# A change to a kernel

A Trainium2 kernel in Tile. Each change is traced through the code before it is run; then its result is given, and at the end why.

## The inputs

From the reference program:

~~~python
D_MODEL = 1024
BATCH = 1
SEQ = 1024
DEPTH = 2
GRID_W = 64
CTX_LEN = 256
Q_BLOCK = 128
ROPE_THETA = 10000.0
EPS = 1e-6
N_MOD = 6
MLA_HEADS = 8
MLA_NOPE = 64
MLA_ROPE = 32
MLA_V = 64
MLA_Q_RANK = 384
MLA_KV_RANK = 256
POOL_WINDOWS = (2, 4, 8, 16)
POOL_WIDTH = 512
POOL_GROUP = POOL_WIDTH // len(POOL_WINDOWS)
MIX0_IN = MLA_Q_RANK + MLA_KV_RANK + MLA_ROPE + POOL_WIDTH
MIX0_OUT = MLA_HEADS * MLA_V + POOL_WIDTH
GQA_HEADS = 8
GQA_KV_HEADS = 2
GQA_HEAD_DIM = 128
GQA_GROUP = GQA_HEADS // GQA_KV_HEADS
GQA_Q_W = GQA_HEADS * GQA_HEAD_DIM
GQA_KV_W = GQA_KV_HEADS * GQA_HEAD_DIM
D_FF = 2816
CONV_W = 3
N_EVEN = (DEPTH + 1) // 2
N_ODD = DEPTH // 2
kernel_name = 'hybrid_mla_pool_gqa_convffn_dit'
_drawn_inputs = setup_inputs
def setup_inputs(seed: int = 0) -> dict:
    key = jax.random.key(seed)
    ks = iter(jax.random.split(key, 32))
    D = D_MODEL
    def normal(shape, scale=1.0):
        return jax.random.normal(next(ks), shape, jnp.float32) * scale
    def gain(shape):
        return 1.0 + 0.05 * normal(shape)
    return {
        'x': normal((BATCH, SEQ, D)),
        'c': normal((BATCH, D)),
        'ctx': normal((BATCH, CTX_LEN, D)),
        'c_ctx': normal((D,)),
        'w_mod': normal((DEPTH, D, N_MOD * D), D ** -0.5),
        'b_mod': normal((DEPTH, N_MOD * D), 0.02),
        'mix0_w_in': normal((N_EVEN, D, MIX0_IN), D ** -0.5),
        'mla_g_q': gain((N_EVEN, MLA_Q_RANK)),
        'mla_w_uq': normal((N_EVEN, MLA_Q_RANK, MLA_HEADS * (MLA_NOPE + MLA_ROPE)), MLA_Q_RANK ** -0.5),
        'mla_g_kv': gain((N_EVEN, MLA_KV_RANK)),
        'mla_w_uk': normal((N_EVEN, MLA_KV_RANK, MLA_HEADS * MLA_NOPE), MLA_KV_RANK ** -0.5),
        'mla_w_uv': normal((N_EVEN, MLA_KV_RANK, MLA_HEADS * MLA_V), MLA_KV_RANK ** -0.5),
        'pool_w': normal((N_EVEN, len(POOL_WINDOWS), POOL_GROUP, POOL_GROUP), POOL_GROUP ** -0.5),
        'pool_scale': gain((N_EVEN, POOL_WIDTH)),
        'mix0_w_out': normal((N_EVEN, MIX0_OUT, D), MIX0_OUT ** -0.5),
        'gqa_w_in': normal((N_ODD, D, GQA_Q_W + 2 * GQA_KV_W), D ** -0.5),
        'gqa_g_q': gain((N_ODD, GQA_HEAD_DIM)),
        'gqa_g_k': gain((N_ODD, GQA_HEAD_DIM)),
        'gqa_w_out': normal((N_ODD, GQA_Q_W, D), GQA_Q_W ** -0.5),
        'ffn_w_up': normal((DEPTH, D, 2 * D_FF), D ** -0.5),
        'ffn_conv_w': normal((DEPTH, CONV_W, D_FF), CONV_W ** -0.5),
        'ffn_conv_b': normal((DEPTH, D_FF), 0.02),
        'ffn_w_down': normal((DEPTH, D_FF, D), D_FF ** -0.5),
        'g_final': gain((D,)),
    }
def setup_inputs(seed=0):
    import zlib
    import numpy as np
    out = dict(_drawn_inputs(seed))
    spreads = {}
    factors = {'ctx': 3.414,
     'mla_g_q': 8.0,
     'mla_g_kv': 5.288,
     'gqa_g_q': 8.0,
     'gqa_g_k': 8.0,
     'ffn_conv_b': 5.111}
    for name, (base, spread) in spreads.items():
        noise = np.random.default_rng([zlib.crc32(name.encode()), seed]).standard_normal(out[name].shape)
        drawn = base * np.exp(spread * noise) if base else spread * noise
        out[name] = __import__('jax').numpy.asarray(drawn.astype(out[name].dtype))
    for name, factor in factors.items():
        out[name] = (out[name] * factor).astype(out[name].dtype)
    return out
~~~

## The kernel

This version passes the check below. Parts that the changes do not touch are left out, as marked.

~~~python
from itertools import cycle, repeat
import numpy as np
import concourse.bass as bass
import concourse.tile as tile
from concourse import mybir
F32 = mybir.dt.float32
F32R = mybir.dt.float32r
BF16 = mybir.dt.bfloat16
AF = mybir.ActivationFunctionType
ALU = mybir.AluOpType
AX = mybir.AxisListType
PSUM = bass.MemoryType.PSUM
# ... lines 13 to 34 left out
def backbone(tc, a):
    nc = tc.nc
    V, S, P, PE, dma = nc.vector, nc.scalar, nc.gpsimd, nc.tensor, nc.sync
    live = []
    def pool(name, bufs, side, space=None):
# ... lines 40 to 71 left out
    def wload(src, n=1024, p=None, tag="w", bufs=2, halves=True):
# ... lines 73 to 75 left out
        def split(act=False, later=False, small=None):
            hi, lo = [p.tile([128, 1024], F32R, name=f"w{z}", tag=tag + z if halves else tag, bufs=bufs) for z in "hl"]
            if small is not None:
                small += small_split(hi, lo, raw, n)
                return hi, lo
            def low(eng=V):
                eng.tensor_sub(lo[:, :n], raw[:, :n], f32(hi[:, :n]))
                return hi, lo
            if act:
                S.copy(hi[:, :n], raw[:, :n])
            else:
                P.tensor_scalar(out=hi[:, :n], in0=raw[:, :n], scalar1=1.0, scalar2=0.0, op0=ALU.mult, op1=ALU.add)
            return low if later else low()
        return split
# ... lines 90 to 116 left out
    def newton(v, ss, n, width, tmp, dst):
# ... lines 118 to 121 left out
        def rest():
            V.tensor_mul(ln, dst, dst)
            V.scalar_tensor_tensor(out=v, in0=ln, scalar=-0.5, in1=v, op0=ALU.mult, op1=ALU.mult)
            V.scalar_tensor_tensor(out=dst, in0=v, scalar=1.5, in1=dst, op0=ALU.add, op1=ALU.mult)
        return rest
    def add_squares(xs, n, tmp, eng=None, acc=None):
        for j, x in enumerate(xs):
# ... lines 129 to 131 left out
            else:
                sq = tmp("y", n)
                S.activation(sq, x, AF.Square)
                (eng or (V if j >= len(xs) - 2 else P)).tensor_add(acc, acc, sq)
        return acc
    def squares(xs, n, tmp, eng=None, acc=None):
# ... lines 138 to 142 left out
    def total(sq, n, psb):
        _, hi, lo = sq
# ... lines 145 to 148 left out
    def rms_of(sq, n, width, tmp, psb, dst):
        newton(sq[0], total(sq, n, psb), n, width, tmp, dst)()
# ... lines 151 to 160 left out
    def modulate1(k, x, r, n, m, first, tmp, dst, pool=True, tag=None):
# ... lines 162 to 206 left out
    def mod_cols(l, n, k, whos, wm=None, spare="y"):
        i = n * 8 + k
        wm = wm or mod_load(l, n, k)
        for j, w in enumerate(whos):
            if j == len(whos) - 1:
                out = wm
            else:
                out = tmp.p.tile([128, D], BF16, name="junk", tag=spare, bufs=tmp.bufs[spare])
# ... lines 215 to 225 left out
        c0, n = CH[c]
# ... lines 227 to 260 left out
    tmp = Tmp(xp, x=2, y=2, z=2, hi=2, lo=2, r=2, mrow=1)
# ... lines 262 to 267 left out
    def split(mt):
        if mt in win and callable(win[mt]):
            win[mt] = win[mt](mt not in (4, 5, 6))
# ... lines 271 to 277 left out
        c0, n = CH[c]
# ... lines 279 to 292 left out
        c0, n = CH[c]
# ... lines 294 to 363 left out
    sq = squares(xin[0], 512, tmp, V)
    t0 = mod_rows(g00)
    r = tmp("r", 512)
    rms_of(sq, 512, D, tmp, psb, r)
# ... lines 368 to 372 left out
    split(4)
    split(5)
# ... lines 375 to 392 left out
    split(6)
# ... lines 394 to 421 left out
    tmp = Tmp(tp, x=3, y=2, hi=2, lo=2, r=1)
# ... lines 423 to 432 left out
    class LowRank:
        def __init__(self, mts, width, gcol, c):
            self.mts, self.width, self.gcol, self.c, self.n = mts, width, gcol, c, CH[c][1]
            self.xs = [raw_of(mt, c) for mt in mts]
            self.sq = squares(self.xs, self.n, tmp, V)
        def sum(self):
            self.ss = total(self.sq, self.n, psb)
        def root(self):
            self.r = tmp("r", self.n)
            self.rest = newton(self.sq[0], self.ss, self.n, self.width, tmp, self.r)
        def apply(self):
            self.rest()
# ... lines 445 to 450 left out
    def rope_eo(e, o, c, dst, rows, keep, eng=P):
        c0, n = CH[c]
# ... lines 453 to 463 left out
        def rest():
            ps = [[t[:rows] for t in tmp.pair(n)] for _ in res]
            for r, (hi, _) in zip(res, ps):
                S.copy(hi, r)
            for i, (r, (hi, lo)) in enumerate(zip(res, ps)):
                V.tensor_sub(lo, r, f32(hi))
                dma.dma_start(dst(i, 0), f32(hi[:keep]))
                dma.dma_start(dst(i, 1), f32(lo[:keep]))
        return rest
# ... lines 473 to 484 left out
        def out(self, c):
            c0, n = CH[c]
            sc = cols[:, PSC + self.g : PSC + self.g + 1]
            hi, lo = tmp.pair(n)
            S.activation(hi, self.b[c], AF.Identity, scale=sc)
            V.scalar_tensor_tensor(out=lo, in0=self.b[c], scalar=sc, in1=f32(hi), op0=ALU.mult, op1=ALU.subtract)
            dma.dma_start(d_po[self.g, 0, :, c0 : c0 + n], f32(hi))
            dma.dma_start(d_po[self.g, 1, :, c0 : c0 + n], f32(lo))
# ... lines 493 to 517 left out
    def window(mt):
# ... lines 519 to 531 left out
        def rest():
            for s0, n in ((PADL, NLAT), (PADC, NCTX)):
                V.tensor_mul(cur[:, s0 : s0 + 8], cur[:, s0 : s0 + 8], edge[:, mt, 0:8])
                V.tensor_mul(cur[:, s0 + n - 8 : s0 + n], cur[:, s0 + n - 8 : s0 + n], edge[:, mt, 8:16])
                V.scalar_tensor_tensor(
                    out=prow[:, s0 : s0 + n], in0=cur[:, s0 : s0 + n], scalar=1.0 / wd, in1=prow[:, s0 : s0 + n],
                    op0=ALU.mult, op1=ALU.subtract,
                )
        return rest
# ... lines 541 to 565 left out
    split(7)
# ... lines 567 to 572 left out
    k0.root()
    split(8)
# ... lines 575 to 579 left out
    k2.root()
# ... lines 581 to 584 left out
    k1.root()
# ... lines 586 to 589 left out
    split(9)
# ... lines 591 to 598 left out
    q0.root()
# ... lines 600 to 605 left out
    q2.root()
    q1.sum()
    b2 = mm_part(9, 2)
    split(3)
    q2.apply()
    q1.root()
# ... lines 612 to 623 left out
        c0, n = CH[c]
# ... lines 625 to 632 left out
    split(2)
# ... lines 634 to 658 left out
    split(1)
# ... lines 660 to 677 left out
    split(0)
# ... lines 679 to 750 left out
    class Attn:
# ... lines 752 to 756 left out
        def slot(self, scores=None):
# ... lines 758 to 776 left out
        def flush(self):
            while self.exps or self.early or self.units or self.late:
                self.slot()
# ... lines 780 to 896 left out
    at = Attn(ap, psS, lambda name: ap.tile([128, 512], F32R, name=name, tag=name, bufs=LATE + 1), prob)
# ... lines 898 to 909 left out
        c0, n = CH[c]
# ... lines 911 to 915 left out
    class Out:
# ... lines 917 to 923 left out
        def split(self, i, act=False, **kw):
            if i < len(self.jobs):
                self.w[i] = self.w[i](act, **kw)
# ... lines 927 to 938 left out
    for h in range(8):
        j, i = h // 2, h % 2
        if i == 0:
# ... lines 942 to 945 left out
            else:
                out0.load(0)
                at.fill += [lambda: None] * 4
                out0.split(0, small=at.fill)
        elif j < 3:
            at.fill += qk(j + 1, lambda: at.bank("T"))
        else:
            out0.load(1)
            out0.split(1, small=at.fill)
# ... lines 955 to 980 left out
    at.flush()
# ... lines 982 to 999 left out
        c0, n = CH[c]
# ... lines 1001 to 1022 left out
    tmp = Tmp(np_, x=3, y=2, z=1, hi=1, lo=1)
    H = {}
    KS = (0, 2, 1, 4, 3, 6, 5, 7)
    class Norm:
# ... lines 1027 to 1029 left out
        def add(self, eng=None, tile_of=None, lag=False):
            x = xs_of(self.c)[self.i]
            self.flush()
# ... lines 1033 to 1035 left out
            else:
                sq = (tile_of or tmp)("y", self.n)
                S.activation(sq, x, AF.Square)
                self.late.append(lambda e=eng or (V if self.i > 5 else P): e.tensor_add(self.acc, self.acc, sq))
                if not lag:
                    self.flush()
            self.i += 1
        def flush(self):
            while self.late:
                self.late.pop()()
        def split(self):
            self.flush()
            self.sq = (self.acc,) + tmp.pair(self.n)
            S.copy(self.sq[1], self.acc)
            V.tensor_sub(self.sq[2], self.acc, f32(self.sq[1]))
        def total(self):
            self.ss = total(self.sq, self.n, psb)
        def root(self):
            self.r = tmp("r", self.n)
            self.rest = newton(self.acc, self.ss, self.n, D, tmp, self.r)
# ... lines 1056 to 1060 left out
        def quick(self):
            s = {f"{x}{k}": f for k in range(8) for x, f in zip("abc", self.mod(k, k in (1, 3)))}
            for x in "a1 a0 b0 a2 c0 b2 a4 c2 b1 b4 a6 c4 c1 a3 b6 a5 c6 b5 a7 c5 b7 b3 c7 c3".split():
# ... lines 1064 to 1086 left out
    def ffn(l, chunks, mods, start, finish):
# ... lines 1088 to 1109 left out
        for f in range(NF):
# ... lines 1111 to 1165 left out
            if f == NF - 1:
                finish(gate, upper, conv, mix, lambda: down(f), product, lambda _, n: fp.tile([128, 1284], F32, name="sq", tag="g", bufs=2)[:, :n])
# ... lines 1168 to 1191 left out
    def windows(o, ends):
        def window(i, pair=None, *fs):
            if i < 15:
                o.split(i + 1, True, later=True)
# ... lines 1196 to 1213 left out
    def start0(gate, upper, conv, mix, down, load, up, mods, wm_tile, *_):
        o = out0
        n0, n2, n1 = [Norm(0, c, 3) for c in (0, 2, 1)]
# ... lines 1217 to 1228 left out
        for i in range(8):
            if i == 0:
                o.split(2, True)
                o.load(3)
                o.product(2)
            if i > 2:
                o.product(i)
                o.split(i + 1, True)
                o.load(i + 2)
            if i == 1:
                o.split(3, True)
# ... lines 1240 to 1249 left out
        n0.split()
# ... lines 1251 to 1255 left out
        n0.root()
        n2.split()
# ... lines 1258 to 1262 left out
        n0.rest()
        n2.root()
        ends.append(n2.rest)
# ... lines 1266 to 1283 left out
        n1.split()
        n2.mods(pool=False, ks=(6, 7))
# ... lines 1286 to 1288 left out
        n1.root()
        gate(2)
        upper(0)
        n1.rest()
# ... lines 1293 to 1307 left out
    def finish0(gate, upper, conv, mix, down, product, spare):
# ... lines 1309 to 1312 left out
        n0, n2, n1 = norms[0], norms[2], norms[1]
# ... lines 1314 to 1334 left out
        n0.split()
# ... lines 1336 to 1344 left out
        n0.root()
# ... lines 1346 to 1348 left out
        n0.rest()
# ... lines 1350 to 1352 left out
        n2.split()
# ... lines 1354 to 1372 left out
        c0, n = CH[c]
# ... lines 1374 to 1385 left out
        c0 = CH[c][0]
# ... lines 1387 to 1402 left out
    def split(eng=P):
        i = wnext.pop(0)
        win[i] = win[i](True, True)(eng)
        getw()
# ... lines 1407 to 1411 left out
    class Key:
        def __init__(self, g, c, b):
            self.g, self.c, self.b, self.n = g, c, b, CH[c][1]
            self.sq = squares([b], self.n, tmp)
        def stat(self):
            n = self.n
            ss, self.r = total(self.sq, n, psb), tmp("r", n)
            self.newton = newton(self.sq[0], ss, n, 128, tmp, self.r)
# ... lines 1420 to 1423 left out
        def rest(self):
            c0, n = CH[self.c]
            t = self.t
            self.newton()
            if self.c < 2:
                V.tensor_mul(t, t, self.r)
            else:
                V.scalar_tensor_tensor(out=t, in0=self.b, scalar=cols[:, G1K : G1K + 1], in1=self.r, op0=ALU.mult, op1=ALU.mult)
            S.copy(k1[self.g][0][:, c0 : c0 + n], t)
# ... lines 1433 to 1437 left out
    class Query:
        def __init__(self, h, c, b):
            self.h, self.c, self.b = h, c, b
            sq, (hi, lo) = tmp("y", 512), tmp.pair(512)
            S.activation(sq, b, AF.Square)
            S.copy(hi, sq)
            V.tensor_sub(lo, sq, f32(hi))
            self.sq = hi, lo
        def stat(self):
# ... lines 1447 to 1450 left out
            for z, x in enumerate(self.sq):
# ... lines 1452 to 1456 left out
        def rest(self):
            if self.h % 4 == 3:
                self.newton()
# ... lines 1460 to 1488 left out
    n2, n1 = norms[2], norms[1]
    bv = {}
    pending, old, later, due = [], None, [], 0
    def splits():
        nonlocal due
        for _ in range(due):
            split()
        due = 0
    def step(between=lambda: None):
# ... lines 1498 to 1501 left out
        if old:
            old.rest()
# ... lines 1504 to 1510 left out
    n2.root()
    n2.rest()
# ... lines 1513 to 1517 left out
    split(V)
    keep_values(range(4), bv)
    n1.split()
    split()
    jobs = [(8, 2), (9, 0), (9, 2), (0, 0), (8, 1), (9, 1)] + [(0, 1)] + [(h, c) for h in range(1, 8) for c in (0, 1)]
    for now, (mt, c) in enumerate(jobs):
# ... lines 1524 to 1533 left out
        if now == 0:
            keep_values((8, 9), bv)
            n1.total()
            n1.root()
            n1.rest()
# ... lines 1539 to 1554 left out
    old.rest()
# ... lines 1556 to 1562 left out
    at = Attn(ap, psS, half, lambda: ap.tile([128, T], F32, name="p", tag="p", bufs=5))
# ... lines 1564 to 1579 left out
    for h in range(8):
        g = h // 4
        for q0 in (0, 256, 512, 768):
            if q0 == 512:
                if h < 7:
                    at.fill += qsplit(h + 1)
                else:
                    out1.load(0)
                    out1.load(1)
                    out1.split(0, True)
# ... lines 1590 to 1606 left out
    at.flush()
    close_psS()
    close_ap()
    close_vp()
    close_keep()
    ps, close_ps = pool("pse", 1, None, PSUM)
    def start1(gate, upper, conv, mix, down, load, up, mods, wm_tile, load_ahead, ahead):
        o = out1
        n0, n1 = Norm(1, 0, 3), Norm(1, 1, 3)
        ends = []
        window = windows(o, ends)
        for i in range(8):
            o.product(i)
            o.split(i + 1, True)
            o.load(i + 2)
            o.update(i, 0)
            n0.add()
        n0.split()
        o.some(8, 1, psb, 0, 4)
        n0.total()
        o.some(8, 1, psb, 4, 4)
        window(8)
        n0.root()
        o.product(9)
        window(9, None, n1.add)
        n0.rest()
        last = lambda: n1.add(V)
        for i in range(10, 15):
            o.product(i)
            window(i, (n0, 2 * i - 20) if i < 14 else None, n1.add if i < 14 else last)
            if i > 12:
                load(0, i - 13)
        o.product(15)
        up(0, 0)
        window(15, None, last)
        gate(0, range(6))
        o.update(15, 1)
        last()
        n1.split()
        gate(0, range(6, 8))
        load_ahead()
        n1.total()
        up(0, 1)
        n1.root()
        upper(0)
        n1.rest()
        up(1, 0)
        load(1, 1)
        n1.quick()
        ahead(0)
        gate(1, n1.QUICK)
        mix(0)
        upper(1)
        down()
        up(1, 1)
        mix(1)
        regions[-1].__exit__(None, None, None)
    def psb(name="b"):
        return ps.tile([128, 512], F32, name=name, tag="b", bufs=8)
    np_, close_n = pool("n2", 1, "right")
    tmp = Tmp(np_, x=3, y=2, z=1, hi=2, lo=2, r=2)
    def finish1(gate, upper, conv, mix, down, product, spare):
        regions.append(tc.manual_schedule(engines=ENGINES))
        regions[-1].__enter__()
        down()
        gate(0)
        gate(1)
        conv(0)
        upper(0)
        upper(1)
        mix(0)
        conv(1)
        mix(1)
        tables("natural_log_exp_and_others", False)
        class Piece:
            def __init__(self, c0, n, pool):
                self.c0, self.n, self.pool, self.acc, self.late = c0, n, pool, tmp("x", n), []
                self.xs = [x[:, c0 : c0 + n] for x in xl]
            def step(self, d):
                product(None, d, self.c0, self.n)()
                self.flush()
# ... lines 1688 to 1694 stand in the diff
                while self.late:
                    self.late.pop()()
            def split(self):
                self.flush()
                self.hi, self.lo = tmp.pair(self.n)
# ... lines 1700 to 1706 stand in the diff
                if k % 2 == 0:
                    V.scalar_tensor_tensor(out=x, in0=x, scalar=g, in1=self.r, op0=ALU.mult, op1=ALU.mult)
                else:
                    S.activation(x, x, AF.Copy, scale=g)
                    P.tensor_mul(x, x, self.r)
                dma.dma_start(a["y"][k, :, self.c0 : self.c0 + self.n], x)
        p, q, r = Piece(0, 512, ()), Piece(512, 256, range(1, 7)), Piece(768, 256, range(1, 7))
        for d in range(8):
            p.step(d)
# ... lines 1716 to 1743 stand in the diff
    ffn(1, (0, 1), (), start1, finish1)
    while live:
        live.pop().__exit__(None, None, None)
def _tiles(w):
    k, m = w.shape
    return w.reshape(k // 128, 128, m // 128, 128).transpose(2, 1, 0, 3).reshape(m // 128, 128, k)
def _columns(v):
    return v.reshape(-1, 128).T
def _rope(dim):
    rows = NLAT // GRID_W
    r = np.repeat(np.arange(rows, dtype=np.float32), GRID_W)
    c = np.tile(np.arange(GRID_W, dtype=np.float32), rows)
    nf = dim // 4
    freq = np.float32(10000.0) ** (-np.arange(nf, dtype=np.float32) / np.float32(nf))
    ang = np.concatenate([r[:, None] * freq, c[:, None] * freq], axis=-1)
    return np.cos(ang).T, np.sin(ang).T
def layout(i):
    i = {k: np.asarray(v) for k, v in i.items()}
    r = {}
    r["xl"] = i["x"][0].T.reshape(8, 128, NLAT)
    r["xc"] = i["ctx"][0].T.reshape(8, 128, NCTX).transpose(1, 0, 2)
    r["cvec"] = np.stack([i["c"][0], i["c_ctx"]])
    r["ccol"] = r["cvec"].reshape(2, 8, 128).transpose(2, 1, 0)
    r["wmodn"] = i["w_mod"][0][:, : 2 * D].reshape(8, 128, 2, 2, 512).transpose(2, 3, 0, 1, 4)
    r["wmodg"] = i["w_mod"][0][:, 2 * D : 3 * D].reshape(1, 8, 128, D)
    r["wmod"] = i["w_mod"].transpose(0, 2, 1).reshape(2, 48, 128, D)
    r["bmod"] = i["b_mod"].reshape(2, 48, 128).transpose(2, 0, 1)
    w = i["mix0_w_in"][0]
    kr = w[:, 640:672]
    e, o = kr[:, 0::2], kr[:, 1::2]
    quad = [e, e, o, o]
    r["win0"] = _tiles(np.concatenate([w[:, 672:], w[:, 384:640], w[:, :384]] + quad + quad, axis=1))
    uq = i["mla_w_uq"][0].reshape(384, 8, 96)
    nope = _tiles(uq[:, :, :64].reshape(384, 512))
    uk = _tiles(i["mla_w_uk"][0])
    r["wqk"] = np.concatenate([nope, uk], axis=2)
    r["weo"] = np.concatenate([_tiles(uq[:, :, i::2].reshape(384, 128))[0] for i in (64, 65)], axis=1)
    r["wuv"] = i["mla_w_uv"][0].reshape(2, 128, 512).transpose(1, 0, 2).reshape(128, 1024)
    r["pw"] = i["pool_w"][0].transpose(1, 0, 2).reshape(128, 512)
    r["wout0"] = _tiles(i["mix0_w_out"][0])
    perm = np.concatenate([np.arange(0, 128, 2), np.arange(1, 128, 2)])
    w = i["gqa_w_in"][0]
    r["win1"] = _tiles(w[:, :1280].reshape(D, 10, 128)[:, :, perm].reshape(D, 1280))
    r["wv1"] = w[:, 1280:].reshape(2, 4, 128, 256).transpose(0, 2, 1, 3).reshape(2, 128, 1024)
    r["wout1"] = _tiles(i["gqa_w_out"][0])
    up = i["ffn_w_up"]
    r["wup"] = up.reshape(2, 8, 128, 2, NF, 128).transpose(0, 4, 3, 2, 1, 5).reshape(2, 2 * NF, 128, 1024)
    r["wdn"] = i["ffn_w_down"].reshape(2, NF, 128, D)
    conv = np.concatenate([i["ffn_conv_w"], i["ffn_conv_b"][:, None, :]], axis=1)
    r["convw"] = conv.reshape(2, 4, NF, 128).transpose(3, 0, 1, 2)
    r["cols"] = np.concatenate(
        [_columns(i["mla_g_q"][0]), _columns(i["mla_g_kv"][0]), _columns(i["pool_scale"][0]),
         _columns(i["gqa_g_q"][0][perm]), _columns(i["gqa_g_k"][0][perm]), _columns(i["g_final"])], axis=1)
    r["ident"] = np.eye(128, dtype=np.float32)
    edge = np.ones((4, 16), np.float32)
    for g, wd in enumerate(WINDOWS):
        t = np.arange(16)
        n = np.clip(t - wd // 2 + wd, 0, 16) - np.clip(t - wd // 2, 0, 16)
        edge[g, :8] = wd / np.minimum(wd, np.arange(8) + wd // 2)
        edge[g, 8:] = wd / np.minimum(wd, 8 - np.arange(8) + wd // 2)
    r["edge"] = np.broadcast_to(edge, (128, 4, 16))
    c, s = _rope(32)
    r["rt"] = np.stack([np.tile(c, (8, 1)), np.tile(s, (8, 1))], axis=1)
    c, s = _rope(128)
    r["rc"] = np.concatenate([c, c])
    r["rs"] = np.concatenate([s, -s])
    return {k: np.ascontiguousarray(v) for k, v in r.items()}
def build(arrays, extra=None):
    import concourse.bacc as bacc
    nc = bacc.Bacc("TRN2", target_bir_lowering=False, num_devices=1, dynamic_dma_scratch_size=1024)
    a = {k: nc.dram_tensor(f"in_{k}", v.shape, mybir.dt.from_np(v.dtype), kind="ExternalInput").ap() for k, v in arrays.items()}
    a["y"] = nc.dram_tensor("out_y", (8, 128, NLAT), F32, kind="ExternalOutput").ap()
    with tile.TileContext(nc) as tc:
        backbone(tc, a)
    return nc
def kernel(**inputs):
    from concourse.bass_utils import run_bass_kernel_spmd
    arrays = layout(inputs)
    nc = build(arrays)
    r = run_bass_kernel_spmd(nc, [{f"in_{k}": v for k, v in arrays.items()}], core_ids=[0])
    y = r.results[0]["out_y"]
    return np.ascontiguousarray(y.reshape(1, D, NLAT).transpose(0, 2, 1))
~~~

## The check

Each version is built for the chip and then run in the instruction-level simulator with its race detector on. The run must end, and the outputs must be finite and agree with the reference within bounds. A version can fail by a data race, a semaphore race, a deadlock, NaN or inf, wrong values, a read of memory that it has not written, or a refusal by the build. The simulator fills memory that was never written with NaN and refuses most reads of bytes that still belong to an earlier tile. Tile gives a tile its slot at its first write; tiles of one tag take their slots in the order in which the code first writes them, while other ready work may be reordered; a deadlock over slots is found when the kernel is built.

## Change 1, to the kernel above

~~~diff
--- before.py
+++ after.py
@@ -1688,7 +1688,7 @@
                 if d == 0:
                     S.activation(self.acc, self.xs[d], AF.Square)
                 else:
-                    sq = tmp("y", self.n)
+                    sq = spare("sq", self.n) if d % 2 else tmp("y", self.n)
                     S.activation(sq, self.xs[d], AF.Square)
                     self.late.append(lambda: (P if d in self.pool else V).tensor_add(self.acc, self.acc, sq))
             def flush(self):
@@ -1700,7 +1700,7 @@
                 S.copy(self.hi, self.acc)
                 V.tensor_sub(self.lo, self.acc, f32(self.hi))
             def root(self):
-                self.r = tmp("r", self.n)
+                self.r = tmp("z" if self.c0 == 768 else "r", self.n)
                 self.rest = newton(self.acc, total((None, self.hi, self.lo), self.n, psb), self.n, D, tmp, self.r)
             def out(self, k):
                 x, g = self.xs[k], cols[:, GFIN + k : GFIN + k + 1]
@@ -1716,28 +1716,30 @@
         p.split()
         for d in range(8):
             q.step(d)
-            if d == 3:
+            if d == 5:
                 p.root()
-            if d == 5:
-                p.rest()
-        q.split()
+        p.rest()
+        q.flush()
         for d in range(8):
             r.step(d)
-            if d in (1, 2, 4, 6):
-                p.out((0, 1, 2, 3)[(1, 2, 4, 6).index(d)])
             if d == 3:
-                q.root()
-            if d == 5:
-                q.rest()
+                p.out(0)
+                q.split()
         r.split()
-        for k in range(4, 8):
+        q.root()
+        p.out(2)
+        r.root()
+        p.out(4)
+        q.rest()
+        for k in range(1, 8, 2):
             p.out(k)
-        for k in range(4):
+        q.out(0)
+        p.out(6)
+        r.rest()
+        for k in range(2, 8, 2):
             q.out(k)
-        r.root()
-        for k in range(4, 8):
+        for k in range(1, 8, 2):
             q.out(k)
-        r.rest()
         for k in range(8):
             r.out(k)
         regions[-1].__exit__(None, None, None)
~~~

### Trace

1. The hunks, in order.
   - `step`: for odd d, `sq` becomes `spare("sq", self.n)` (tag `g`, 2 slots, F32 [128,1284] cut to n columns). Even d stays on tag `y`.
   - `root`: the piece with `c0 == 768` takes its `r` tile from tag `z` (1 slot) instead of `r` (2 slots).
   - Driver, q loop: `p.root()` moves from d=3 to d=5, and `p.rest()` from d=5 to after the loop. `q.split()` becomes `q.flush()`.
   - Driver, r loop: `p.out(0)` and `q.split()` come at d=3, and all other outputs go after the loop.
   - Driver, tail: `r.split`, `q.root`, `p.out(2)`, `r.root`, `p.out(4)`, `q.rest`, p odd, `q.out(0)`, `p.out(6)`, `r.rest`, q 2/4/6, q odd, r 0..7.

2. Is `spare` callable this way? `finish` receives `lambda _, n: fp.tile([128, 1284], F32, name="sq", tag="g", bufs=2)[:, :n]`. The call passes "sq" and 512 or 256, both at most 1284. The result is an SBUF F32 slice. `S.activation(sq, ..., AF.Square)` writes all n columns before `tensor_add(self.acc, self.acc, sq)` reads the same n. GpSimd may read it because it is SBUF. The printed size equals the tag's own spare size, so this call asks for no larger spare slot.

3. Does the deferred lambda see the right tile? `self.late.append(lambda: ... sq)` closes over `sq` and `d`, which are locals of one `step` call. A later step has its own locals. For p, d=1: `late` holds the add for sq1. Step 2 runs `self.flush()` before making sq2. At d=7, `p.split()` flushes sq7. No stale closure arises.

4. Slots of `g`. p writes spares at d=1, 3, 5, 7. d=5 reuses the slot of d=1, whose add was issued at step 2. d=7 reuses that of d=3, flushed at step 4. q's d=1 reuses p's d=5. r's d=1 reuses q's d=5; q's d=7 is flushed by `q.flush()` after the loop, before r's d=3 needs that slot. So successive spares never wait on a later instruction.

5. What of the gate tiles held in `g` beforehand? Could p's d=3 spare wait on a tile that `product` still needs at d=7 and in q and r? `conv(1)` and `mix(1)` precede the pieces. The gate body is left out, as is the operand that `product` reads. The lambda makes an F32 tile for this tag, and `spare` is handed to both finish functions for use in this phase. No printed line makes `product` read tag `g`, so no cycle follows from the printed code; this remains a residual risk.

6. Slots of `y` (2). p's y squares are d=2, 4, 6; q's are 2, 4, 6 and r's 2, 4, 6. Each is flushed one step later. `newton` lines 118 to 121 are left out, including the tag of `ln`. If `ln` is on `y`: at q d=5, sq2 and sq4 are both consumed, so `ln` of p takes one slot and sq6 the other. No further y tile comes before `p.rest()`. After r7 all squares are flushed or on `g`. `q.root()` takes one y and `r.root()` the other, then `q.rest()` frees the first. Two live at two slots fits exactly.

7. Could `ln` be on another tag that now overflows? `LowRank` calls `newton` with `Tmp(tp, x=3, y=2, hi=2, lo=2, r=1)`, which lists no `z`, so `z` is unlikely. On `x`, three accs share three slots. After `p.rest()` p's acc is free; `ln` of q would take it, and `ln` of r would then wait for `q.rest()`, issued later on VectorE. The tag is not printed, so nothing is decided from it.

8. Slots of `x`. p, q and r accs are three tiles at three slots. Earlier accs belong to `Norm` n0 and n1 in `start1`, whose `rest()` is already issued. This closes on `x=3`.

9. Slots of `hi`/`lo` (2). p's pair is written by `p.split()` and read by `total` in `p.root()` at q d=5. q's pair is written at r d=3 into the other slot. r's pair, at `r.split()`, takes p's slot, whose matmuls were issued long before. q's pair waits for `q.root()`, which is issued after r's copy, but r's copy does not need q's slot. No cycle.

10. Slots of `r` and `z`. p.r and q.r fill the two `r` slots; n0's and n1's were used up by `n1.quick()` and the earlier windows. With `r.root()` now before every q output and before p's odd ones, a third tile on `r` would wait on those odd p outputs. The `z` choice avoids that: `self.c0 == 768` holds for r only. `z=1` has no other printed user in `finish1`, and the slot exists in this `Tmp`. Its 256 columns are written through `dst` before `V.tensor_mul(ln, dst, dst)` reads them.

11. Values. `q.split()` follows all eight q adds: d=7's add is in `q.flush()`. `p.rest()` precedes `p.out(0)`, `q.rest()` precedes `q.out(0)`, and `r.rest()` precedes the first `r.out`. p outputs are 0, 2, 4, 1, 3, 5, 7, 6; q outputs are 0, 2, 4, 6, 1, 3, 5, 7; r outputs are 0..7. Each is issued once, so `x` is scaled once.

12. Does `p.out(0)` inside r's loop disturb r? It writes columns 0:512 of `xl[0]`; r reads 768:1024. The ranges are disjoint, and Tile tracks the tensors in any case.

13. PSUM. `psb` has 8 slots. Only `ss` of q and r are opened back to back, after the products. The Trainium skill warns against two engines on one bank at once; each psb tile is a separate 2 KiB bank, and dependencies on one tile are ordered. ScalarE functions stay Square, Copy and those of `newton`.

14. Weighing: no certain fault appears. The riskiest new access is r's root while q's and p's tiles are live. It is closed for the `r` tag by `tmp("z" if self.c0 == 768 else "r", self.n)`, and for `y` by exactly two slots. Remaining doubt lies in the unseen tag of `ln` and the gate tiles in `g`, either of which would show as a deadlock. The forecast is a pass.

Verdict before the run: it passes the check (chance of passing: 80 in 100).

### Result

The version passed the check.

## Why change 1 passed

A near version deadlocked:

~~~text
DeadlockException: Deadlock detected!
Tile r_26301 (needed by I-26308, InstActivation from kernel.py::121) is waiting for a slot of tag 'r' (without tag= or offset=, a tile's tag is its name) of pool 'n2' (bufs=2); all of that tag's slots are held by r_26161, r_26291.
If the tiles on a line above must be live at the same time, raise bufs= for their tag or give some of them another tag.
  line 1824, in kernel: nc = build(arrays)
  line 1818, in build: with tile.TileContext(nc) as tc:
~~~

From that version to this one:

~~~diff
--- before.py
+++ after.py
@@ -1701,5 +1701,5 @@
                 V.tensor_sub(self.lo, self.acc, f32(self.hi))
             def root(self):
-                self.r = tmp("r", self.n)
+                self.r = tmp("z" if self.c0 == 768 else "r", self.n)
                 self.rest = newton(self.acc, total((None, self.hi, self.lo), self.n, psb), self.n, D, tmp, self.r)
             def out(self, k):
~~~

The riskiest place is the third root. The new tail calls `r.root()` after `q.root()` but before `p.out(4)`, the odd p outputs and `p.out(6)`, and before every q output. At that point p's and q's `self.r` are both still to be read, and tag `r` has two slots in `tmp = Tmp(np_, x=3, y=2, z=1, hi=2, lo=2, r=2)`. In the old order all of p's outputs preceded `r.root()`, so two slots were enough.

The line that keeps it right is `self.r = tmp("z" if self.c0 == 768 else "r", self.n)`. Only the last piece starts at 768, so it takes the single `z` slot, and the printed tail gives that tag no second user.

The near version differs only in that line. Its build stopped with `r_26301` waiting for tag `r` of pool `n2` with bufs=2, held by `r_26161` and `r_26291`. The message does not name the pieces; likely these are r's tile waiting on p's and q's. The waiting write is an InstActivation of the root, and in the written order the reads that would free p's slot come later.

The rule comes from the message and the task's statement of Tile: a tile needs a slot at its first write, and a cycle over slots is found in the build. `q.split()` still follows `q.flush()`, and each `rest()` precedes its piece's outputs.

On a chip. No chip run of this version is shown, and a pass in the simulator leaves that open.

The trace in hindsight. The forecast was right. Step 10 decided it and named the very wait of the near version.

One step has false words. Step 7: "p's acc is free; ln of q would take it". `r.step(0)` writes r's acc before `q.root()`, so r's acc is the next `x` tile there. Step 11: "all eight q adds" is seven, since d=0 writes `self.acc` directly with `S.activation`.

Steps 5, 6, 7 and 13 rested partly on left-out lines: the `gate` and `product` bodies and the tag of `ln`. The pass settles that neither the spares in `g` nor `ln` blocks the build here; it does not show which tag `ln` uses. Step 10's account of n0's and n1's tiles also rested on unprinted code.

To carry over. When a root is moved ahead of another piece's outputs, count how many of its result tiles are still to be read at the new first write, against that tag's `bufs`, and check that a tag borrowed for the extra one is free.
